# A change to a kernel

A Trainium2 kernel in raw Bass for eight cores. Each change is traced through the code before it is run; then its result is given, and at the end why.

## The inputs

From the reference program:

~~~python
D_MODEL = 2048
BATCH = 4
SEQ = 4096
DEPTH = 1
POOL_WIDTH = D_MODEL // 2
POOL_WINDOWS = (2, 4, 8, 16)
N_POOL_GROUPS = len(POOL_WINDOWS)
POOL_GROUP = POOL_WIDTH // N_POOL_GROUPS
CONV_WIDTH = D_MODEL // 2
CONV_KERNEL = 31
D_FF = ((8 * D_MODEL // 3 + 255) // 256) * 256
N_BRANCHES = 2
IN_WIDTH = POOL_WIDTH + 2 * CONV_WIDTH + N_BRANCHES * D_MODEL
FFN_RESIDUAL_WEIGHT = 0.5
EPS = 1e-6
kernel_name = "gated_pool_conformer_macaron_block"
def setup_inputs(seed: int = 0) -> dict:
    key = jax.random.key(seed)
    ks = jax.random.split(key, 24)
    f32 = jnp.float32
    def nrm(k, shape, fan_in, scale=1.0):
        return (jax.random.normal(k, shape, f32) * (scale * fan_in ** -0.5)).astype(f32)
    def gain(k, shape):
        return (1.0 + 0.02 * jax.random.normal(k, shape, f32)).astype(f32)
    L = DEPTH
    return {
        "x": jax.random.normal(ks[0], (BATCH, SEQ, D_MODEL), f32),
        "ffn1_norm": gain(ks[1], (L, D_MODEL)),
        "ffn1_w_in": nrm(ks[2], (L, D_MODEL, 2 * D_FF), D_MODEL),
        "ffn1_w_out": nrm(ks[3], (L, D_FF, D_MODEL), D_FF),
        "mix_norm": gain(ks[4], (L, D_MODEL)),
        "w_in": nrm(ks[5], (L, D_MODEL, IN_WIDTH), D_MODEL),
        "b_in": (0.02 * jax.random.normal(ks[6], (L, IN_WIDTH), f32)).astype(f32),
        "pool_w_grp": nrm(ks[7], (L, N_POOL_GROUPS, POOL_GROUP, POOL_GROUP), POOL_GROUP),
        "pool_scale": gain(ks[8], (L, POOL_WIDTH)),
        "pool_w_proj": nrm(ks[9], (L, POOL_WIDTH, D_MODEL), POOL_WIDTH),
        "conv_dw": nrm(ks[10], (L, CONV_KERNEL, CONV_WIDTH), CONV_KERNEL),
        "conv_b": (0.02 * jax.random.normal(ks[11], (L, CONV_WIDTH), f32)).astype(f32),
        "conv_ln_g": gain(ks[12], (L, CONV_WIDTH)),
        "conv_ln_b": (0.02 * jax.random.normal(ks[13], (L, CONV_WIDTH), f32)).astype(f32),
        "conv_w_proj": nrm(ks[14], (L, CONV_WIDTH, D_MODEL), CONV_WIDTH),
        "w_out": nrm(ks[15], (L, D_MODEL, D_MODEL), D_MODEL),
        "ffn2_norm": gain(ks[16], (L, D_MODEL)),
        "ffn2_w_in": nrm(ks[17], (L, D_MODEL, 2 * D_FF), D_MODEL),
        "ffn2_w_out": nrm(ks[18], (L, D_FF, D_MODEL), D_FF),
        "final_norm": gain(ks[19], (D_MODEL,)),
    }
~~~

## The kernel

This version passes the check below. Parts that the changes do not touch are left out, as marked.

~~~python
from collections import deque
from contextlib import ExitStack
import numpy as np
import concourse.bass as bass
import concourse.mybir as mybir
from concourse.bass_utils import run_bass_kernel_spmd
F32 = mybir.dt.float32
BF16 = mybir.dt.bfloat16
F16 = mybir.dt.float16
AF = mybir.ActivationFunctionType
ALU = mybir.AluOpType
D = 2048
DFF = 5632
NKD = D // 128
# ... lines 15 to 18 left out
TB = 1024
TA = TB + HALO
# ... lines 21 to 24 left out
KCONV = 31
INW = POOLW + 2 * CONVW + 2 * D
EPS = 1e-6
NBANK = 8
NRAW = 3
PE, ACT, DVE, POOL, SP = "tensor", "scalar", "vector", "gpsimd", "sync"
# ... lines 31 to 34 left out
C_NF = C_N3 + NKD
# ... lines 36 to 40 left out
C_CVK = C_LNB + 8
C_EPS = C_CVK + 8 * KCONV
# ... lines 43 to 47 left out
XB0 = 0
YB0 = 59136
CV0 = 116480
SM0 = 124800
TL0 = 132992
BIGB = 172544
class Buf:
    __slots__ = ("name", "w", "r", "alias")
    def __init__(self, name):
        self.name = name
        self.w = None
        self.r = []
        self.alias = ()
class Prog:
    def __init__(self, nc, stack):
        self.nc = nc
        self.stack = stack
        self.q = {e: [] for e in ENGS}
        self.sems = {}
        self.cnt = {}
        self.seen = {e: {} for e in ENGS}
        for e in ENGS:
            self.newsem(e)
    def newsem(self, key):
        self.sems[key] = self.stack.enter_context(self.nc.semaphore("s_" + str(key)))
        self.cnt[key] = 0
        return key
    def _deps(self, eng, reads, writes):
        need = {}
        def add(tok):
# ... lines 78 to 102 left out
    def op(self, eng, fn, reads=(), writes=(), semkey=None, incval=1):
        waits = self._deps(eng, reads, writes)
        key = semkey if semkey is not None else eng
# ... lines 106 to 108 left out
        sem = sems[key]
        def emit(e, waits=waits, fn=fn, sem=sem, incval=incval):
            for k, v in waits:
                e.wait_ge(sems[k], v)
            fn(e).then_inc(sem, incval)
# ... lines 114 to 120 left out
    def wait_for(self, eng, bufs):
        waits = self._deps(eng, bufs, ())
        sems = self.sems
        def emit(e, waits=waits):
            for k, v in waits:
                e.wait_ge(sems[k], v)
        self.q[eng].append(emit)
    def emit_all(self):
        with self.nc.Block() as block:
            for ename in ENGS:
                lst = self.q[ename]
# ... lines 132 to 137 left out
class Unit:
    __slots__ = ("ap", "bufs")
    def __init__(self, ap, bufs):
        self.ap, self.bufs = ap, bufs
class Weights:
    def __init__(self, P, raw, dr, plan, staged):
        self.P, self.raw, self.dr = P, raw, dr
        self.plan = plan
        self.staged = staged
        self.asked = []
        self.units = []
        self.pos = 0
        self.ends = []
        self.freed = 0
        self.gate = None
        self.half = [Buf(f"raw{i}") for i in range(2 * NRAW)]
        self.semk = {e: [P.newsem(f"raw{e}{i}") for i in range(2 * NRAW)] for e in (POOL, SP)}
    def fits(self, key):
        size = 2 if key[0].startswith("ffn") or key[0] == "w_in" else 1
        lo = self.pos + (self.pos % size)
        old = self.ends[self.freed - 1] if self.freed else 0
        return lo + size - old <= 2 * NRAW, lo, size
    def send(self, key):
        name, idx = key
        _, lo, size = self.fits(key)
# ... lines 163 to 167 left out
        dst = self.raw[:, 2048 * h:2048 * h + n]
        bufs = self.half[h:h + size]
        if name in self.staged:
            assert self.staged[name][idx].w is not None
            self.P.op(SP, lambda e: e.dma_start(out=dst, in_=src), reads=[self.staged[name][idx]], writes=bufs,
                      semkey=self.semk[SP][h], incval=16)
        else:
            if self.gate is not None and self.units:
                self.P.wait_for(POOL, self.gate)
                self.gate = None
            self.P.op(POOL, lambda e: e.dma_start(out=dst, in_=src), writes=bufs, semkey=self.semk[POOL][h],
# ... lines 179 to 185 left out
    def get(self, name, idx):
        n = len(self.asked)
        self.asked.append((name, idx))
        if self.plan is None:
            self.send((name, idx))
        else:
            assert self.plan[n] == (name, idx)
            self.pump()
            assert len(self.units) > n
        return self.units[n]
    def release(self, k=1):
        self.freed += k
        self.pump()
def emit_program(nc, st, dr, plan):
    P = Prog(nc, st)
    def sb(name, shape, dt):
        return st.enter_context(nc.sbuf_tensor(name, shape, dt))
    BIG = sb("BIG", [128, BIGB // 4], F32)
    CST = sb("CST", [128, NCST], F32)
    ONES = sb("ONES", [128, 128], F32)
    RS = [sb("RSA", [128, TA], F32), sb("RSB", [128, TB], F32)]
    LNT = sb("LNT", [128, TB], F32)
    UH = sb("UH", [128, 8, 16], F32)
    raw = sb("raw", [128, 4096 * NRAW], F16)
# ... lines 210 to 212 left out
    def region(name, lo, nbytes):
        assert lo + nbytes <= BIGB, name
        b = Buf(name)
        marks.append((lo, lo + nbytes, b))
        return b
    def view(lo, shape, dt):
        n = int(np.prod(shape))
        sz = 4 if dt is F32 else 2
        ap = BIG[:, lo // 4:(lo + n * sz) // 4]
        if dt is not F32:
            ap = ap.bitcast(dt)
        if len(shape) == 1:
            return ap
        if len(shape) == 2:
            return ap.rearrange("p (a b) -> p a b", b=shape[1])
        if len(shape) == 3:
            return ap.rearrange("p (a b c) -> p a b c", b=shape[1], c=shape[2])
        return ap.rearrange("p (a b c d) -> p a b c d", b=shape[1], c=shape[2], d=shape[3])
    class Half:
        pass
    HA, HB, HC = Half(), Half(), Half()
    HA.i, HA.T, HA.w, HA.np, HA.off = 0, TA, TA // 4, 2, HALO
    HB.i, HB.T, HB.w, HB.np, HB.off = 1, TB, TB // 2, 1, 0
    HC.i, HC.T, HC.w, HC.np, HC.off = 0, TB, TB // 2, 1, 0
    F11, F21, F22, FT4, FT1, FT2, FT3 = range(7)
    class Forms:
        def __init__(self, name, lo, w, np_):
            self.w, self.np = w, np_
            v = view(lo, (8, np_, 7 * w), BF16).rearrange("p k n (f w) -> p k n f w", w=w)
            self.v = [v[:, :, p] for p in range(np_)]
            self.b = [[[region(f"{name}{p}_{k}_{f}", lo + ((k * np_ + p) * 7 + f) * w * 2, w * 2)
                        for f in range(7)] for k in range(8)] for p in range(np_)]
        def rhs(self, f, k, p):
# ... lines 246 to 251 stand in the diff
    FX = Forms("FX", XB0, HB.w, 1)
    FY = Forms("FY", YB0, HB.w, 1)
    HMB = Forms("HMB", YB0, HB.w, 1)
    class Tile4:
        def __init__(self, name, lo, w):
            self.t = view(lo, (4, w), F32)
            self.b = [region(f"{name}q{i}", lo + i * w * 4, w * 4) for i in range(4)]
            self.w = w
            self.sem = P.newsem(name)
            self.sem2 = P.newsem(name + "g")
        def rows(self):
            return self.t.rearrange("p (m n) w -> p m (n w)", m=2)
    class Pair2:
        def __init__(self, tile, i):
            self.t, self.b = tile.t[:, 2 * i:2 * i + 2, :], tile.b[2 * i:2 * i + 2]
    UTA = [Tile4(f"uta{i}", lo, HA.w) for i, lo in
           enumerate([TL0 + 4224 * i for i in range(8)] + [YA0 + 59136, TL0 + 33792])]
# ... lines 269 to 278 stand in the diff
            self.t = view(lo, (n,) if m == 1 else (m, n), dt)
            self.b = region(name, lo, m * n * sz)
            self.sem = P.newsem(name) if sem else None
            self.n = n
    ROWP = [Row(f"rowp{i}", TL0 + 12672 + 8192 * i, TB, F32, 2) for i in range(2)]
    ROWX = [Row(f"rowx{i}", lo, TB, F32, 2) for i, lo in enumerate((SM0 - 8192, XB0 + 50944))]
    STG = [Row(f"stg{i}", 162048 + 2048 * i, TB, BF16) for i in range(4)]
    STGB = [[Row(f"stgb{i}", lo, TB, BF16) for i, lo in
             enumerate([XB0 + 49152 + 2048 * i for i in range(4)] + [166144, 168192])],
            [Row(f"stgc{i}", YB0 + 32768 + 2048 * i, TB, BF16) for i in range(6)]]
    GAB = [Row(f"gab{i}", lo, TB, BF16) for i, lo in enumerate((TL0 + 24576, TL0 + 26624, 164096, 170240))]
    PLO = [Row(f"plo{i}", lo, TB, BF16) for i, lo in enumerate((162048, 166144, 168192))]
    SQB = Row("sqb", TL0 + 32768, TB, sem=False)
# ... lines 292 to 298 left out
    for S, mx in enumerate(MXS):
# ... lines 300 to 319 left out
        lo = (TL0, TL0 + 16384)[S]
        mx.TMP = [Row(f"tmp{S}{i}", lo + 2048 * i, 512, sem=False) for i in range(4)]
        lo = (XB0 + 49152, TL0 + 24576)[S]
        mx.MP = [Row(f"mp{S}{i}", lo + 4096 * i, TB, sem=False) for i in range(2)]
# ... lines 324 to 327 left out
    SQ = [Row(f"sq{i}", TL0 + i * 2112, 528, sem=False) for i in range(8)]
# ... lines 329 to 331 left out
    for a in range(n):
        lo, hi, _ = marks[order[a]]
        for c in range(a + 1, n):
            l2, h2, b2 = marks[order[c]]
            if l2 >= hi:
                break
            al[order[a]].append(b2)
            al[order[c]].append(marks[order[a]][2])
    for i in range(n):
        marks[i][2].alias = tuple(al[i])
    b_stage = {nm: [Buf(f"{nm}_{i}") for i in range(24)] for nm in ("ffn1_o16", "ffn2_o16")}
    W = Weights(P, raw, dr, plan, b_stage)
    to_stage = deque([("ffn1", c * 8 + m) for c in range(3) for m in range(8)]
                     + [("ffn2", i) for i in range(24)])
    s_st = [P.newsem(f"st{i}") for i in range(6)]
# ... lines 347 to 352 stand in the diff
    b_CST = Buf("CST")
    b_ONES = Buf("ONES")
    b_UH = [Buf(f"UH{j}") for j in range(8)]
    b_bank = [Buf(f"bank{i}") for i in range(NBANK)]
    s_c = P.newsem("cload")
    s_x0 = [P.newsem(f"x0{i}") for i in range(9)]
    b_D = {}
    for nm in ("x", "X1", "X2", "out"):
        b_D[nm] = [[[Buf(f"{nm}{h}_{j}_{p}") for p in range(2)] for j in range(NKD)] for h in range(2)]
    b_GD = [[Buf(f"gd{S}_{j}") for j in range(8)] for S in range(2)]
    b_CD = [[Buf(f"cd{S}_{j}") for j in range(8)] for S in range(2)]
    s_mx = [P.newsem(f"mx{q}") for q in range(8)]
# ... lines 365 to 368 left out
    state = {"bank": 0, "tmp": 0, "stg": 0, "pe": 0.0, "dve": 0.0, "t": 0, "mxr": 0, "go": 0, "set": 0, "bg": 0.0,
# ... lines 370 to 372 left out
    bg = deque()
    slow = deque()
    hot = deque()
    between = deque()
    timed = []
    held = set()
    pending = set()
    late = deque()
    late4 = deque()
    early = deque()
    def nbank(hold=False):
        i = state["bank"]
        while i in held:
            i = (i + 1) % NBANK
        state["bank"] = (i + 1) % NBANK
        if hold:
            held.add(i)
        return i
# ... lines 391 to 394 left out
    def cst(c):
        return CST[:, c:c + 1]
    def vec(cost, fn, reads, writes):
        state["dve"] = max(state["dve"], state["pe"] - 3.0) + cost
        P.op(DVE, fn, reads=reads, writes=writes)
    def vt(cost, out, in0, in1, op, reads, writes):
        vec(cost, lambda e: e.tensor_tensor(out=out, in0=in0, in1=in1, op=op), reads, writes)
    def vs(cost, out, in0, scalar, in1, op0, op1, reads, writes):
        vec(cost, lambda e: e.scalar_tensor_tensor(out=out, in0=in0, scalar=scalar, in1=in1, op0=op0, op1=op1),
            reads, writes)
    def c1(n):
        return n / 960.0 + 0.16
    def c2(n):
        return n / 1920.0 + 0.1
    def act(out, in_, func, reads, writes, **kw):
        P.op(ACT, lambda e: e.activation(out=out, in_=in_, func=func, **kw), reads=reads, writes=writes)
    def dma(out, in_, reads, writes, sem):
        P.op(SP, lambda e: e.dma_start(out=out, in_=in_), reads=reads, writes=writes, semkey=sem, incval=16)
# ... lines 413 to 424 left out
    def flush(q):
        while q or timed:
            while q:
                q.popleft()()
                drain(between)
            if timed:
                timed.pop(0)[1]()
    def drain(q):
        while q:
            q.popleft()()
# ... lines 435 to 457 left out
        P.op(PE, fn, reads=reads, writes=[b_bank[bank]])
        state["pe"] += len(pairs) * (w / 2400.0 + 0.0025)
    def bk(bank, w):
        return banks[bank][:, 0:w]
    def ones_sum(rhs, rbufs, bank, w, start, stop):
        P.op(PE, lambda e: e.matmul(bk(bank, w), ONES[:], rhs, start=start, stop=stop),
             reads=rbufs + [b_ONES], writes=[b_bank[bank]])
        state["pe"] += 4 * w / 2400.0
    def rstd(bank, h, t0, w):
        rs = RS[h][:, t0:t0 + w]
        act(rs, bk(bank, w), AF.Sqrt, [b_bank[bank], b_CST], [b_RS[h]], bias=cst(C_EPS))
        vec(w * 6 / 960.0, lambda e: e.reciprocal(out=rs, in_=rs), [b_RS[h]], [b_RS[h]])
    def some_stats(h, gs):
        bks = []
# ... lines 472 to 474 left out
        for (t0, w), bank in zip(gs, bks):
            rstd(bank, h, t0, w)
            held.discard(bank)
    def all_stats(h, T):
        some_stats(h, groups(T))
    def groups(T):
        return [(i * (T // 4), T // 4) for i in range(4)] if T == TA else [(0, 512), (512, 512)]
    def stats_later(h, T, us, then=None):
        pending.add(h)
        def fin():
            all_stats(h, T)
            pending.discard(h)
            if then is not None:
                then()
# ... lines 489 to 508 stand in the diff
            self.n = 0
# ... lines 510 to 515 stand in the diff
                self.slot[n] = W.get(name, idx)
        def nxt(self, part):
            n = self.n + 1
            if n == self.stop:
                return
            if n >= len(self.lst):
                if self.follow is not None:
                    self.follow.sums(0, part)
                return
            self.sums(n, part)
        def sums(self, n, part):
            if part == 0:
                for m in range(n):
                    self.fetch(m)
                while len(self.lst[n]) == 2:
                    self.fetch(n)
                    n += 1
                self.fetch(n)
# ... lines 534 to 540 stand in the diff
        def plain(self):
            n = self.n
            self.fetch(n)
            self.n += 1
            return self.slot[n]
        def run(self, forms, jobs, first=False, hook=None):
# ... lines 547 to 562 stand in the diff
        bases = [0, 4] if np_ == 2 else [4 * state["set"]]
        if np_ == 1:
            state["set"] ^= 1
        for base in bases:
            if hook is None or base == bases[0]:
                held.update(range(base, base + 4))
# ... lines 569 to 575 stand in the diff
            base = bases[p]
            G, Z, K, V = range(base, base + 4)
            job = jobs[p]
            start = step < 2
            if first and start and (p == 0 or hook is None):
                part(p, step, range(nk - 1, nk), False, True)
            else:
                part(p, step, range(nk), start, True)
            run = (lambda fn: fn()) if wait is None else wait.append
            if step == 0:
                act(bk(K, w), bk(G, w), AF.Copy, [b_bank[G]], [b_bank[K]])
            elif step == 1:
                drain(early)
                act(job.t7, bk(Z, w), AF.Copy, [b_bank[Z]], [job.b7])
            elif step == 2:
                act(bk(V, w), bk(G, w), AF.Copy, [b_bank[G]], [b_bank[V]])
            elif step == 4:
                act(bk(Z, w), bk(V, w), AF.Copy, [b_bank[V]], [b_bank[Z]])
            elif step == 5:
                drain(late)
                vt(c1(2 * w), job.low, PSUM[:, G:G + 2, 0:w], job.t7.unsqueeze(1).to_broadcast([128, 2, w]), ALU.add,
                   [b_bank[G], b_bank[Z], job.b7], job.blow)
                if job.lower is not None:
                    if np_ == 1 or wait is not None:
                        run(lambda: job.lower())
                    else:
                        lows.append(job.lower)
                if p == np_ - 1:
# ... lines 604 to 612 stand in the diff
                elif step == 4:
                    nxt(1)
                    nxt(2)
            if 1 <= step <= 4 and late4:
                late4.popleft()()
            if np_ == 1 or step < 4:
                run_bg()
        def firsts(p):
            part(p, 0, range(nk - 1), True, False)
            part(p, 1, range(nk - 1), True, False)
        if hook is not None:
            for p in range(np_):
                held.update(range(bases[p], bases[p] + 4))
                if first and p == 0:
                    firsts(p)
                wait = []
                for step in range(7):
                    do(step, p, wait)
                hook(p)
                for fn in wait:
                    fn()
                held.difference_update(range(bases[p], bases[p] + 4))
        else:
# ... lines 636 to 641 left out
            for base in bases:
                held.difference_update(range(base, base + 4))
    def make_forms(forms, k, p):
        v, b = forms.v[p], forms.b[p][k]
        w = forms.w
        vt(c2(2 * w), v[:, k, FT1::2, :], v[:, k, FT3:F21:-4, :], v[:, k, F11::6, :], ALU.subtract,
           [b[FT3], b[F22], b[F11]], [b[FT1], b[FT3]])
        vt(c2(w), v[:, k, FT2, :], v[:, k, F22, :], v[:, k, FT1, :], ALU.subtract, [b[F22], b[FT1]], [b[FT2]])
        vt(c2(w), v[:, k, FT4, :], v[:, k, F21, :], v[:, k, FT2, :], ALU.subtract, [b[F21], b[FT2]], [b[FT4]])
    def top(forms, k, p):
        return forms.v[p][:, k, F11::6, :], [forms.b[p][k][F11], forms.b[p][k][FT3]]
    def bottom(forms, k, p):
        return forms.v[p][:, k, F21:F22 + 1, :], forms.b[p][k][F21:F22 + 1]
    class Job:
        def __init__(self, t, b, lower, upper):
            n = len(b)
            self.t7, self.b7 = t[:, n - 1, :], b[n - 1]
            self.low, self.blow = t[:, n - 2:n, :], b[n - 2:n]
            self.lower, self.upper = lower, upper
    def rs2(h, p, w):
        return RS[h][:, p * 2 * w:(p + 1) * 2 * w].rearrange("p (n w) -> p n w", w=w)
    def scale2(out, ob, in_, ib, h, p, w):
        vt(c1(2 * w), out, in_, rs2(h, p, w), ALU.mult, ib + [b_RS[h]], ob)
    class Ffn:
        def __init__(self, nm, h, hf, hid, src, dst, un=False):
            win, self.h, self.hf, self.hid, self.un = nm + "_w_in", h, hf, hid, un
            self.src, self.dst = src, dst
            A = h is HA
            if A:
                self.gt = [[UTA[4], UTA[5]], [UTA[6], UTA[7]]]
                self.up = [[Pair2(UTA[p], i) for p in range(2)] for i in range(2)]
            else:
                self.gt = [[UTB[2]], [UTB[3]]]
                self.up = [[Pair2(UTB[0], i)] for i in range(2)]
            lst = []
# ... lines 677 to 684 left out
        def chunk_in(self, c, lo=0, hi=None, hook=None, arm=False):
# ... lines 686 to 689 left out
            for i in range(lo, CHUNKS[c] if hi is None else hi):
                tg, tu = self.gt[self.i % 2], self.up[self.i % 2]
                self.i += 1
                def gate(p):
                    t, b = tg[p].t, tg[p].b
                    def upper(ps, pb):
                        if un:
                            scale2(t[:, 0:2, :], b[0:2], ps, pb, h.i, p, w)
                            late.append(lambda: act(t, t, AF.Silu, b, b))
                            late.append(lambda: late4.append(lambda: vt(c1(4 * w), tg[p].rows(), tg[p].rows(),
                                                    RS[h.i][:, p * 2 * w:(p + 1) * 2 * w].unsqueeze(1)
                                                    .to_broadcast([128, 2, 2 * w]), ALU.mult, b + [b_RS[h.i]], b)))
                        else:
                            act(t[:, 0:2, :], ps, AF.Silu, pb, b[0:2])
                            late.append(lambda: act(t[:, 2:4, :], t[:, 2:4, :], AF.Silu, b[2:4], b[2:4]))
                    def lower():
                        scale2(t[:, 2:4, :], b[2:4], t[:, 2:4, :], b[2:4], h.i, p, w)
                    return Job(t, b, lower if un else None, upper)
                def up(p):
                    u, g = tu[p], tg[p]
                    def lower():
                        while late4:
                            late4.popleft()()
                        out, ob = bottom(self.hid, i, p)
                        vs(c1(2 * w), out, u.t, 0.5, g.t[:, 2:4, :], ALU.mult, ALU.mult, u.b + g.b[2:4], ob)
                    def upper(ps, pb):
                        out, ob = top(self.hid, i, p)
                        vs(c1(2 * w), out, ps, 0.5, g.t[:, 0:2, :], ALU.mult, ALU.mult, pb + g.b[0:2], ob)
                        make_forms(self.hid, i, p)
# ... lines 719 to 726 left out
            drain(late)
            drain(late4)
        def xrows(self, nm, m, p):
            h = self.h
            d = dr[nm + "AB"[h.i]].rearrange("q (a m) t -> q a m t", a=2)
            return d[:, :, m, p * 2 * h.w:(p + 1) * 2 * h.w], [b_D[nm][h.i][m + 8 * a][p] for a in range(2)]
        def chunk_out(self, c, un=None, homes=None, stats=True, add=False):
            h = self.h
            w, np_ = h.w, h.np
            full = c == len(CHUNKS) - 1 and stats
            first = c == 0 and self.src != self.dst
            ut = UTA if h is HA else UTB
            grp = [ut[i:i + np_] for i in range(0, len(ut) - np_ + 1, np_)]
            if homes is not None:
                cts, xts = [[t] for t in homes], grp[1:4]
            elif full and h is HA:
                cts, xts = grp[0:3], grp[3:5]
            elif full:
                cts, xts = grp[0:3], grp[3:4]
            elif first or add:
                cts, xts = grp[0:2], grp[2:4]
            else:
                cts, xts = grp[2:4] + grp[0:2], []
            nm_in = self.src if first else self.dst
            def load_x(m):
                for p in range(np_):
                    t = xts[m % len(xts)][p]
                    ap, db = self.xrows(nm_in, m, p)
                    dma(t.rows(), ap, db, t.b, t.sem)
            def put(m, p, t):
                ap, db = self.xrows(self.dst, m, p)
                if xts:
                    dma(ap, t.rows(), t.b, db, t.sem)
                else:
                    P.op(POOL, lambda e: e.dma_start(out=ap, in_=t.rows(), accum_op=ALU.add),
                         reads=t.b, writes=db, semkey=t.sem2, incval=16)
            def job(m, p):
# ... lines 764 to 766 left out
                def lower():
                    vt(c1(2 * w), t.t[:, 2:4, :], t.t[:, 2:4, :], x.t[:, 2:4, :], ALU.add, b[2:4] + x.b[2:4], b[2:4])
                def upper(ps, pb):
# ... lines 770 to 789 left out
            def gain(p, m, t):
                F = (HMA, HMB)[h.i]
# ... lines 792 to 795 left out
            def square(p, a, m, t, x):
                rows = t.rows()[:, a, :]
                bt = t.b[2 * a:2 * a + 2]
                if len(xts) == 1:
                    xr, bx = SQB.t, [SQB.b]
                else:
                    xr, bx = x.rows()[:, a, :], x.b[2 * a:2 * a + 2]
                act(xr, rows, AF.Square, bt, bx)
                rs = RS[h.i][:, p * 2 * w:(p + 1) * 2 * w]
                if m == 0 and a == 0:
                    vec(c2(2 * w), lambda e: e.tensor_copy(out=rs, in_=xr), bx, [b_RS[h.i]])
                else:
                    vt(c1(2 * w), rs, rs, xr, ALU.add, bx + [b_RS[h.i]], [b_RS[h.i]])
            for m in range(len(xts)):
                load_x(m)
            lasts = [[], []]
            for m in range(8):
                self.u.run(self.hid, [job(m, p) for p in range(np_)], m == 0)
            drain(late)
            drain(late4)
            for fn in lasts[0]:
                fn()
# ... lines 818 to 823 stand in the diff
            vs(c1(2 * w), out, rows[a].rearrange("p (n w) -> p n w", w=w), cst(cg + k + 8 * a), rs2(h, p, w),
               ALU.mult, ALU.mult, rbufs + [b_RS[h], b_CST], ob)
        make_forms(forms, k, p)
    def gain_forms(forms, k, p, rows, rbufs, cg):
        w = forms.w
        for (out, ob), a in ((top(forms, k, p), 0), (bottom(forms, k, p), 1)):
            act(out, rows[a].rearrange("p (n w) -> p n w", w=w), AF.Copy, rbufs + [b_CST], ob, scale=cst(cg + k + 8 * a))
        make_forms(forms, k, p)
    def pair_rows(nm, h, k):
        return dr[nm + "AB"[h]].rearrange("q (a m) t -> q a m t", a=2)[:, :, k, :]
    def pair_load(nm, h, k, r):
        dma(r.t, pair_rows(nm, h, k), [b_D[nm][h][k + 8 * a][p] for a in range(2) for p in range(2)], [r.b], r.sem)
    def prep_stats(nm, h):
# ... lines 837 to 839 left out
        def add(k, a):
            r = ROWP[k % 2]
            rs, x = RS[h][:, 0:TB], r.t[:, a, :]
# ... lines 843 to 869 left out
    def prep_forms(nm, h, cg, forms, pace=0.0, tiles=None, ks=range(8), last=6.0):
# ... lines 871 to 877 left out
        for n in range(-1, N):
            def step(n=n):
# ... lines 880 to 889 left out
    LNV = ((CG.t[:, 0:TB], CG.b, CG.sem), (CC.t, CC.b, CC.sem))
    def conv_bg(S):
        cur = {}
        def load(j):
# ... lines 894 to 896 left out
            bufs = [b_GD[0][j]] + ([b_GD[1][j]] if S else [])
            if S == 0:
                dma(t.t, dr["GD0"][j], bufs, [t.b], t.sem)
            else:
                dma(t.t[:, 0:HALO], dr["GD0"][j][:, TB:TA], bufs, [t.b], t.sem)
                dma(t.t[:, HALO:HALO + TB], dr["GD1"][j], bufs, [t.b], t.sem)
# ... lines 903 to 922 left out
        def done(j):
            dma(dr["CD"][S, j], CC.t, [CC.b], [b_CD[S][j]], CC.sem)
# ... lines 925 to 936 left out
        def square_add(c, cb, sq, sb_):
            mu, q = RS[S][:, 0:TB], LNT[:]
            def add(acc, ab, src, b):
# ... lines 940 to 944 left out
            def first():
# ... lines 946 to 956 left out
        def again(n=0):
            if n < len(missed):
                t, b, sem = LNV[n % 2]
                dma(t, dr["CD"][S, missed[n]], [b_CD[S][missed[n]]], [b], sem)
                slow.appendleft(lambda: again(n + 1))
            if n:
                t, b, _ = LNV[(n - 1) % 2]
                for fn in square_add(t, b, t, b)[::-1]:
                    slow.appendleft(fn)
            else:
                idle(8.0)
# ... lines 968 to 993 left out
    def ln_bg(S):
        tiles = LNV if S else [(r.t, r.b, r.sem) for r in LNX]
        todo = slow if S else bg
        mu, q = RS[S][:, 0:TB], LNT[:]
        def load(j):
            t, b, sem = tiles[j % 2]
            dma(t, dr["CD"][S, j], [b_CD[S][j]], [b], sem)
        def use(j):
            t, b, _ = tiles[j % 2]
            vt(c1(TB), t, t, mu, ALU.subtract, [b, b_RS[S]], [b])
            vt(c1(TB), t, t, q, ALU.mult, [b, b_LNT], [b])
        def put(j):
            t, b, _ = tiles[j % 2]
# ... lines 1007 to 1027 left out
    def proj(ws, m, h, hb, t0, w, nk=NKD, kw=128):
        bank = nbank()
# ... lines 1030 to 1033 left out
        lst = [("w_in", j, 8) for j in range(8)]
# ... lines 1035 to 1038 left out
    def mix_a(S, U, ready, hook):
        mx = MXS[S]
        F, h = (HMA, HMB)[S], (HA, HB)[S]
        w, np_ = h.w, h.np
        T = h.T
# ... lines 1044 to 1046 left out
        lo = 0 if S == 0 else HALO
# ... lines 1048 to 1050 left out
            def job(p):
                t = head.popleft() if head else rot("t", tiles)
                r = t.rows()
                def lower():
                    scale2(t.t[:, 2:4, :], t.b[2:4], t.t[:, 2:4, :], t.b[2:4], S, p, w)
                    if fin_lower is not None:
                        early.append(lambda: fin_lower(p, r[:, 1, :], t.b[2:4]))
                def upper(ps, pb):
                    scale2(t.t[:, 0:2, :], t.b[0:2], ps, pb, S, p, w)
                    early.append(lambda: fin_upper(p, r[:, 0, :], t.b[0:2]))
                    if both is not None:
                        early.append(lambda: both(p, r, t.b))
                return Job(t.t, t.b, lower, upper)
            return [job(p) for p in range(np_)]
        for j in range(8):
# ... lines 1066 to 1068 left out
            def both(p, r, b, j=j, go=go):
                a, z = span(p)
                def fin():
                    vs(c1(2 * w), go.t[:, lo + a:lo + z], r[:, 1, :], cst(C_BIN + 8 + j), r[:, 0, :], ALU.add, ALU.mult,
                       b + [b_CST], [go.b])
                    if p == np_ - 1:
                        dma(dr[f"GD{S}"][j], go.t[:, lo:lo + T], [go.b], [b_GD[S][j]], go.sem)
# ... lines 1076 to 1102 left out
        def u_unit(b):
            drain(hot)
# ... lines 1105 to 1122 left out
        def gates(i, col, nm, bufs):
            st = [rot("stg", STG) for _ in range(2)]
            def put(m):
                j, s = 2 * i + m, st[m]
                def fn(p, r, rb):
# ... lines 1128 to 1131 left out
                    if p == np_ - 1:
                        dma(dr[nm][S, j], s.t, [s.b], [bufs[S][j]], s.sem)
                return fn
            U.run(F, pair(put(0), put(1)))
        def grp(gi):
            drain(hot)
# ... lines 1138 to 1142 left out
            for m in range(2):
# ... lines 1144 to 1149 left out
                dma(dr["MXD"][S][:, j, :], mr.t, [mr.b], [b_MXD[S][j]], mr.sem)
# ... lines 1151 to 1161 left out
        drain(early)
# ... lines 1163 to 1167 left out
    def staged(t, nm, S, bufs, j):
        src = dr[nm][S, j] if nm != "MD" else dr[nm][j]
        dma(t.t, src, [bufs[j]], [t.b], t.sem)
        return t
    def pool_proj(S):
        mx = MXS[S]
        live = {j: staged(GAB[j % 4], "GA", S, b_GA[S], j) for j in range(3)}
        for cb in range(8):
            ws = W.get("pool_w_proj", cb)
            for m in range(2):
# ... lines 1178 to 1188 left out
                dma(dr["MD"][j], o.t, [o.b], [b_MD[j]], o.sem)
            W.release()
    def mix_b(S, with_pool, then=None):
# ... lines 1192 to 1199 left out
        for cb in range(8):
            wp = W.get("pool_w_proj", cb) if with_pool else None
            ws = W.get("conv_w_proj", cb)
            for m in range(2):
# ... lines 1204 to 1207 left out
                for s in range(2):
                    sl = slice(s * 512, (s + 1) * 512)
                    if with_pool:
                        bank = proj(wp, m, mx.MX, mx.b_MX, s * 512, 512, 8, 256)
# ... lines 1212 to 1217 left out
                    bank = proj(ws, m, mx.CN, mx.b_CN, s * 512, 512, 8, 256)
# ... lines 1219 to 1225 left out
        def load(j):
            t = mx.MR[j % len(mx.MR)]
            dma(t.t, x1[:, j, off:off + TB], b_D["X1"][S][j], [t.b], t.sem)
            return t
        rows = {j: load(j) for j in range(2)}
        for j in range(NKD):
            ws = W.get("w_out", j)
# ... lines 1233 to 1235 left out
            bks = [nbank(True) for _ in range(2)]
# ... lines 1237 to 1248 left out
            dma(dr["X2" + "AB"[S]][:, j, :], r.t, [r.b], b_D["X2"][S][j], r.sem)
            rs = RS[S][:, 0:TB]
# ... lines 1251 to 1256 left out
    class _V:
        def __init__(self, r):
            self.t, self.b, self.sem = r.t[:, 0:TB], r.b, r.sem
    MR2 = [_V(CG), _V(CC)]
    def final_bg(h):
        x2, rs = dr["X2" + "AB"[h]], RS[h][:, 0:TB]
        def load(k):
            r = MR2[k % 2]
            dma(r.t, x2[:, k, :], b_D["X2"][h][k], [r.b], r.sem)
        def square(k):
            r = MR2[k % 2]
            act(r.t, r.t, AF.Square, [r.b], [r.b])
# ... lines 1269 to 1274 left out
        def norm(k):
            r = MR2[k % 2]
            vs(c1(TB), r.t, r.t, cst(C_NF + k), rs, ALU.mult, ALU.mult, [r.b, b_RS[h], b_CST], [r.b])
            dma(dr["out" + "AB"[h]][:, k, :], r.t, [r.b], b_D["out"][h][k], r.sem)
# ... lines 1279 to 1305 left out
    PIECES = ((0, 4), (8, 12), (4, 8), (12, 16))
    xp = [(p, lo, hi) for p in range(2) for lo, hi in PIECES]
    xp[7:] = [(1, 12, 15), (1, 15, 16)]
    for i, (p, lo, hi) in enumerate(xp):
        dma(view(x0_at[p][lo], (hi - lo, 528), F32), dr["xA"][:, lo:hi, p * 528:(p + 1) * 528], [], b_X0[p][lo:hi],
            s_x0[i])
    W.gate = b_X0[1]
    F = Ffn("ffn1", HA, HFA, HIA, "x", "X1", un=True)
    F.u.begin()
    for B in (2, 3, 6, 7):
        P.op(PE, lambda e, B=B: e.matmul(bk(B, 264), ONES[:], CST[:, 0:264], start=True, stop=True),
             reads=[b_ONES, b_CST], writes=[b_bank[B]])
# ... lines 1318 to 1325 left out
    def x_tiles(i):
        lo, hi = PIECES[i]
        return [(k, SQ[4 * (i % 2) + k - lo]) for k in range(lo, hi)]
    def x_prep(p, i):
        lo, hi = PIECES[i]
# ... lines 1331 to 1366 left out
        F.chunk_in(c, hook=x_stats if c == 0 else None)
# ... lines 1368 to 1370 left out
        F.chunk_out(c, un=C_N2)
    prep_stats("x", 1)
    FB = Ffn("ffn1", HB, FY, FX, "x", "X1")
# ... lines 1374 to 1378 left out
    F = FB
    for c in range(3):
        state["ffn"] = c < 2
        F.chunk_in(c, arm=c == 0)
# ... lines 1383 to 1385 left out
        F.chunk_out(c, un=C_N2)
# ... lines 1387 to 1399 left out
    F = Ffn("ffn2", HC, FX, FY, "X2", "X2")
    F.u.begin()
    for c in range(2):
        F.u.stop = (21 if c == 0 else 43) + 1 if c else None
        F.chunk_in(c)
        F.chunk_out(c, add=c == 1)
    F.u.stop = None
    need_cn(1)
    mix_b(1, False)
    stats_later(1, TB, 30.0)
    F.u.begin()
    F.chunk_in(2)
    run_timed(1)
    prep_forms("X2", 1, C_N3, FX, 5.0, [ROWX[(0, 1, 0, 1, 0, 1, 0, 0)[k]] for k in range(8)])
    FB = Ffn("ffn2", HB, FX, FY, "X2", "X2")
    F.u.follow = FB.u
    F.chunk_out(2, stats=False, add=True)
    flush(bg)
    final_bg(0)
# ... lines 1419 to 1436 stand in the diff
SHAPES = {
    "ffn1_w_in": (44, 4096), "ffn2_w_in": (44, 4096), "w_in": (28, 4096), "w_out": (16, 2048),
    "pool_w_grp": (4, 512), "pool_w_proj": (8, 2048), "conv_w_proj": (8, 2048),
}
def build_nc(plan):
    nc = bass.Bass("TRN2", target_bir_lowering=False)
    dr = {}
    def din(name, shape):
        dr[name] = nc.dram_tensor(name, list(shape), F32, kind="ExternalInput").ap()
    def dint(name, shape, dt=F32):
        dr[name] = nc.dram_tensor(name, list(shape), dt, kind="Internal").ap()
# ... lines 1448 to 1454 left out
        for c, np_ in enumerate(CHUNKS):
            din(f"{nm}{c}", (8, 128, 4 * np_ * 128))
            parts += [dr[f"{nm}{c}"][m] for m in range(8)]
        dr[nm] = parts
        dr[nm[0:4] + "_o16"] = []
        for c, np_ in enumerate(CHUNKS):
# ... lines 1461 to 1473 left out
    for h in "AB":
        dr["out" + h] = nc.dram_tensor("out" + h, [128, NKD, TB], F32, kind="ExternalOutput").ap()
# ... lines 1476 to 1501 left out
def quads(w, kpairs, mpairs):
    K, M = w.shape
# ... lines 1504 to 1518 left out
        for c, np_ in enumerate(CHUNKS):
# ... lines 1520 to 1528 left out
    for lo, n in ((0, 4), (24, 8), (40, 8)):
# ... lines 1530 to 1557 left out
def kernel(**inputs):
    if "nc" not in _NC_CACHE:
        _, plan = build_nc(None)
# ... lines 1561 to 1569 left out
~~~

## The check

Each version is built for the chip and then run in the instruction-level simulator with its race detector on. The run must end, and the outputs must be finite and agree with the reference within bounds. A version can fail by a data race, a semaphore race, a deadlock, NaN or inf, wrong values, a read of memory that it has not written, or a refusal by the build. The simulator fills memory that was never written with NaN and refuses most reads of bytes that still belong to an earlier tile. The race detector takes semaphore waits and drains, with what follows from them, as order. Queue order serves between TensorE's matmuls and transposes, except in the row-tile case below; on another engine it does not order a compute instruction's write after an earlier compute instruction's read, whatever the distance. It also counts as data races, when nothing orders them, two engines on one PSUM bank and 32-partition quadrant, reads included; two matmuls from different row tiles of one tiling mode into one bank and quadrant; and two Pool instructions in which different Q7 cores both read or both write the same 16 partitions, the cores being counted from each operand's start partition. A wait on an engine's compute instruction covers its earlier compute instructions. Most reads of SBUF or PSUM bytes last written under another tensor's name are refused, padding included.

## Change 1, to the kernel above

~~~diff
--- before.py
+++ after.py
@@ -246,6 +246,13 @@
             return self.v[p][:, k, f, :]
         def buf(self, f, k, p):
             return self.b[p][k][f]
+    class Cols:
+        def __init__(self, forms, lo, hi):
+            self.f, self.lo, self.hi, self.w = forms, lo, hi, hi - lo
+        def rhs(self, f, k, p):
+            return self.f.v[p][:, k, f, self.lo:self.hi]
+        def buf(self, f, k, p):
+            return self.f.b[p][k][f]
     HFA = Forms("HFA", XA0, HA.w, 2)
     HIA = Forms("HIA", YA0, HA.w, 2)
     HMA = Forms("HMA", XA0, HA.w, 2)
@@ -269,10 +276,12 @@
     UTB = [Tile4(f"utb{i}", TL0 + 8192 * i, HB.w) for i in range(4)]
     XTX = [Tile4(f"xtx{i}", XB0 + i * 8192, HB.w) for i in range(7)]
     class Sums:
-        def __init__(self, name, lo):
-            self.v = view(lo, (4, 1024), F16)
-            self.b = [region(f"{name}{q}", lo + 2048 * q, 2048) for q in range(4)]
-    SM = Sums("sm", SM0)
+        def __init__(self, v, b):
+            self.v, self.b = v, b
+    def sums_at(name, lo):
+        v = view(lo, (4, 1024), F16)
+        return Sums([v[:, q, :] for q in range(4)], [region(f"{name}{q}", lo + 2048 * q, 2048) for q in range(4)])
+    SM, SM2 = sums_at("sm", SM0), sums_at("sn", CV0)
     class Row:
         def __init__(self, name, lo, n, dt=F32, m=1, sem=True):
             sz = 4 if dt is F32 else 2
@@ -347,6 +356,10 @@
     b_st = [Buf(f"st{i}") for i in range(6)]
     b_RS = [Buf("RSA"), Buf("RSB")]
     b_LNT = Buf("LNT")
+    SM3 = Sums([t[:, 512 * i:512 * (i + 1)].bitcast(F16) for t in (RS[0], LNT) for i in range(2)],
+               [b for b in (b_RS[0], b_LNT) for i in range(2)])
+    b_OUT = [[[Buf(f"o{m}_{a}_{s}") for s in range(2)] for a in range(2)] for m in range(8)]
+    s_out = [P.newsem(f"out{i}") for i in range(4)]
     for i in range(2):
         MXS[1].CN.append(RS[0][:, 512 * i:512 * (i + 1)].bitcast(BF16))
         MXS[1].b_CN.append(b_RS[0])
@@ -489,20 +502,20 @@
         later(us, fin)
     PRODUCTS = ((("raw", 0), F11, 0), (("sum", 2), FT3, 1), (("sum", 1), FT2, 0), (("raw", 1), F21, 2),
                 (("sum", 0), FT1, 3), (("raw", 3), FT4, 0), (("sum", 3), F22, 3))
-    def make_sums(ws, nk, part):
+    def make_sums(ws, nk, part, sm):
         L = nk * 128
         q = ws.ap.rearrange("p (q l) -> p q l", q=4)
         rb = ws.bufs
-        s = SM.v[:, :, 0:L]
-        b = SM.b
+        s = [v[:, 0:L] for v in sm.v]
+        b = sm.b
         if part == 0:
-            vt(c2(L), s[:, 2, :], q[:, 0, :], q[:, 2, :], ALU.subtract, rb, [b[2]])
+            vt(c2(L), s[2], q[:, 0, :], q[:, 2, :], ALU.subtract, rb, [b[2]])
         elif part == 1:
-            vt(c2(L), s[:, 0, :], q[:, 2, :], q[:, 3, :], ALU.add, rb, [b[0]])
+            vt(c2(L), s[0], q[:, 2, :], q[:, 3, :], ALU.add, rb, [b[0]])
         elif part == 2:
-            vt(c2(L), s[:, 1, :], s[:, 0, :], q[:, 0, :], ALU.subtract, rb + [b[0]], [b[1]])
+            vt(c2(L), s[1], s[0], q[:, 0, :], ALU.subtract, rb + [b[0]], [b[1]])
         else:
-            vt(c2(L), s[:, 3, :], q[:, 1, :], s[:, 1, :], ALU.subtract, rb + [b[1]], [b[3]])
+            vt(c2(L), s[3], q[:, 1, :], s[1], ALU.subtract, rb + [b[1]], [b[3]])
     class Units:
         def __init__(self, lst):
             self.lst = lst
@@ -510,6 +523,7 @@
             self.slot = {}
             self.stop = None
             self.follow = None
+            self.alt = {}
         def fetch(self, n):
             if n not in self.slot:
                 name, idx = self.lst[n][:2]
@@ -534,7 +548,7 @@
             else:
                 while len(self.lst[n]) == 2:
                     n += 1
-            make_sums(self.slot[n], self.lst[n][2], part)
+            make_sums(self.slot[n], self.lst[n][2], part, self.alt.get(n, SM))
         def begin(self):
             for part in range(3):
                 self.sums(self.n, part)
@@ -547,16 +561,20 @@
             n = self.n
             nk = self.lst[n][2]
             ws = self.slot[n]
-            wino(ws, nk, forms, jobs, self.nxt, first, hook)
+            wino(ws, nk, forms, jobs, self.alt.get(n, SM), self.nxt, first, hook)
             self.n += 1
+            if n not in self.alt:
+                W.release()
+            drain(between)
+        def again(self, n, forms, jobs):
+            wino(self.slot[n], self.lst[n][2], forms, jobs, self.alt[n], None, False, None)
             W.release()
-            drain(between)
         def arm(self, forms):
             ws = self.slot[self.n]
             k = 0
             for B in (2, 3, 6, 7):
                 mms(B, forms.w, [(ws.ap[:, 0:128], forms.rhs(F11, k, 0))], ws.bufs + [forms.buf(F11, k, 0)], True, True)
-    def wino(ws, nk, forms, jobs, nxt, first, hook):
+    def wino(ws, nk, forms, jobs, sm, nxt, first, hook):
         w = forms.w
         raw4 = ws.ap.rearrange("p (q l) -> p q l", q=4)
         np_ = len(jobs)
@@ -569,7 +587,7 @@
         lows = deque()
         def part(p, step, ks, start, stop):
             (kind, a), f, bi = PRODUCTS[step]
-            A, rb = (raw4[:, a, :], ws.bufs) if kind == "raw" else (SM.v[:, a, :], [SM.b[a]])
+            A, rb = (raw4[:, a, :], ws.bufs) if kind == "raw" else (sm.v[a], [sm.b[a]])
             mms(bases[p] + bi, w, [(A[:, k * 128:(k + 1) * 128], forms.rhs(f, k, p)) for k in ks],
                 rb + [forms.buf(f, k, p) for k in ks], start, stop)
         def do(step, p, wait=None):
@@ -604,9 +622,11 @@
                     drain(lows)
             elif step == 6:
                 run(lambda: job.upper(PSUM[:, K:K + 2, 0:w], [b_bank[K], b_bank[V]]))
-            if p == 0 and step == 0:
-                make_sums(ws, nk, 3)
-            if p == np_ - 1:
+            if p == 0 and step == 0 and nxt is not None:
+                make_sums(ws, nk, 3, sm)
+            if p == np_ - 1 and nxt is None and step == 2:
+                drain(late)
+            elif p == np_ - 1 and nxt is not None:
                 if step == 2:
                     drain(late)
                     nxt(0)
@@ -818,6 +838,77 @@
             late4.extend(lasts[1])
             if un is None:
                 drain(late4)
+        def chunk_last(self, c, homes, xts, cut):
+            h, w, u = self.h, self.h.w, self.u
+            rs = RS[h.i][:, 0:TB].rearrange("p (n w) -> p n w", w=w)
+            n0 = u.n + 5
+            u.alt = {n0: SM, n0 + 1: SM2, n0 + 2: SM3}
+            def load_x(m):
+                t = xts[m % 3]
+                ap, db = self.xrows(self.dst, m, 0)
+                dma(t.rows(), ap, db, t.b, t.sem)
+            def job(m, lo, hi):
+                t, x = homes[m], xts[m % 3]
+                b = t.b
+                n = 2 * (hi - lo)
+                def pick(v, a):
+                    return v.t[:, 2 * a:2 * a + 2, lo:hi]
+                def lower():
+                    vt(c1(n), pick(t, 1), pick(t, 1), pick(x, 1), ALU.add, b[2:4] + x.b[2:4], b[2:4])
+                def square(a):
+                    bx = x.b[2 * a:2 * a + 2]
+                    act(pick(x, a), pick(t, a), AF.Square, b[2 * a:2 * a + 2], bx)
+                    r = rs[:, :, lo:hi]
+                    if m == 0 and a == 0:
+                        vec(c2(n), lambda e: e.tensor_copy(out=r, in_=pick(x, a)), bx, [b_RS[h.i]])
+                    else:
+                        vt(c1(n), r, r, pick(x, a), ALU.add, bx + [b_RS[h.i]], [b_RS[h.i]])
+                    if a == 1 and m + 3 < 8:
+                        load_x(m + 3)
+                def upper(ps, pb):
+                    vt(c1(n), pick(t, 0), ps, pick(x, 0), ALU.add, pb + x.b[0:2], b[0:2])
+                    late4.extend([lambda: square(0), lambda: square(1)])
+                return Job(t.t[:, :, lo:hi], b, lower, upper)
+            def stats(lo, hi):
+                if state["bank"] % 4 < 2:
+                    state["bank"] = 4 * state["set"] + 2
+                bks = [nbank(True) for _ in range(2)]
+                for i in range(2):
+                    ones_sum(rs[:, i, lo:hi], [b_RS[h.i]], bks[i], hi - lo, True, True)
+                for i in range(2):
+                    act(rs[:, i, lo:hi], bk(bks[i], hi - lo), AF.Sqrt, [b_bank[bks[i]], b_CST], [b_RS[h.i]], bias=cst(C_EPS))
+                vec((hi - lo) * 12 / 960.0, lambda e: e.reciprocal(out=rs[:, :, lo:hi], in_=rs[:, :, lo:hi]),
+                    [b_RS[h.i]], [b_RS[h.i]])
+                held.difference_update(bks)
+            def norm(m, a, lo, hi):
+                t = homes[m]
+                v, bt, k = t.t[:, 2 * a:2 * a + 2, lo:hi], t.b[2 * a:2 * a + 2], m + 8 * a
+                vs(c1(2 * (hi - lo)), v, v, cst(C_NF + k), rs[:, :, lo:hi], ALU.mult, ALU.mult,
+                   bt + [b_RS[h.i], b_CST], bt)
+                o = dr["out" + "AB"[h.i]][:, k, :].rearrange("p (n w) -> p n w", w=w)[:, :, lo:hi]
+                dma(o, v, bt, [b_OUT[m][a][lo > 0]], s_out[m % 4])
+            for m in range(3):
+                load_x(m)
+            for m in range(5):
+                u.run(self.hid, [job(m, 0, w)], m == 0)
+            for m in range(5, 8):
+                u.run(Cols(self.hid, 0, cut), [job(m, 0, cut)])
+            drain(late)
+            drain(late4)
+            for m in range(5, 8):
+                u.again(n0 + m - 5, Cols(self.hid, cut, w), [job(m, cut, w)])
+                if m == 5:
+                    stats(0, cut)
+                    for j in range(8):
+                        for a in range(2):
+                            bg.append(lambda j=j, a=a: norm(j, a, 0, cut))
+            drain(late)
+            drain(late4)
+            stats(cut, w)
+            flush(bg)
+            for m in range(8):
+                for a in range(2):
+                    norm(m, a, cut, w)
     def norm_forms(forms, k, p, rows, rbufs, cg, h):
         w = forms.w
         for (out, ob), a in ((top(forms, k, p), 0), (bottom(forms, k, p), 1)):
@@ -1419,18 +1510,11 @@
     F = FB
     for c in range(3):
         F.chunk_in(c)
-        homes = XTX + [UTB[0]] if c == 2 else None
-        F.chunk_out(c, homes=homes, add=True)
+        if c < 2:
+            F.chunk_out(c, add=True)
     flush(bg)
-    all_stats(1, TB)
-    for m in range(8):
-        for a in range(2):
-            t = homes[m]
-            rows, bt = t.rows()[:, a, :], t.b[2 * a:2 * a + 2]
-            k = m + 8 * a
-            vs(c1(TB), rows, rows, cst(C_NF + k), RS[1][:, 0:TB], ALU.mult, ALU.mult, bt + [b_RS[1], b_CST], bt)
-            dma(dr["outB"][:, k, :], rows, bt, b_D["out"][1][k], t.sem)
-    P.wait_for(SP, [b for h in b_D["out"] for row in h for b in row])
+    F.chunk_last(2, XTX + [UTB[0]], UTB[1:4], 192)
+    P.wait_for(SP, [b for row in b_D["out"][0] for b in row] + [b for r in b_OUT for a in r for b in a])
     if plan is not None:
         P.emit_all()
     return W.asked
~~~

### Trace

1. Hunks in order.
 - `Cols`: a column window over a `Forms`, with `rhs` sliced and `buf` the parent's.
 - `Sums` now takes lists of views and Bufs. `SM` stays at SM0; `SM2` is new at CV0.
 - `SM3` lies over RS[0] and LNT as F16. `b_OUT` has 8×2×2 Bufs. `s_out` has four semaphores.
 - `make_sums` takes `sm`. `Units` gets `alt` and `again`, and `run` withholds `W.release()` for units in `alt`.
 - `wino` takes `sm`, and `nxt` may be None.
 - `chunk_last` is new: 5 full-width units, 3 units on columns 0:192, then the same 3 on 192:512, with two statistics and two norm passes.
 - The ending calls `chunk_last`, and the final SP wait changes.

2. Does SM2 fit? FY spans YB0 = 59136 plus 8·7·512·2 = 57344, ending at 116480 = CV0. SM2 ends at 116480 + 8192 = 124672, below SM0 = 124800. Any other tenant of CV0 is found through `marks`, since `sums_at` calls `region`. No corruption here.

3. Is SM3 legal, and does it destroy live data? RS[0] is 1056 fp32 wide, and slices 0:512 and 512:1024 each become 1024 F16; LNT is 1024 fp32. L = nk·128, and these chunks use 8 pairs at most, so L ≤ 1024. RS[0] serves `final_bg(0)`, whose items were queued into background work; `flush(bg)` stands before `chunk_last`. Sums for n0+2 are made during run n0+1, later still. The two halves of RS[0] share `b_RS[0]`, which only makes the tracking coarser.

4. Do the sums of the three postponed units survive? `alt` maps n0→SM, n0+1→SM2, n0+2→SM3. Run n0 prepares n0+1 into SM2; run n0+1 prepares n0+2 into SM3; part 3 is made at step 0 of each run, because there `nxt is not None`. Run n0+2 finds `n >= len(self.lst)` with `follow` None and prepares nothing. SM still holds n0's sums when `again(n0, ...)` begins.

5. Can the weight ring hold them? The keys start with `ffn`, so each takes two of 2·NRAW = 6 halves. While n0+2 is fetched, units up to n0−1 are released and n0, n0+1, n0+2 occupy six halves. `lo + size - old <= 6` holds. `again` releases three times in order, and the request order is unchanged, so the plan matches. No deadlock.

6. x tiles: m uses xts[m % 3]. m=0,1,2 are loaded at once; square(1) of m loads m+3 for m ≤ 4. Middle trip m=2 loads 5 into xts[2]; m=4's squares pop during run 5 and load 7 into xts[1]. For m=5..7 the first pass squares only columns 0:192 into x, so x columns 192:512 are intact for `again`, and no further load overwrites them.

7. Statistics: m=0 copies full-width squares into rs, and later trips add. After the first pass of m=7, `drain(late4)` completes columns 0:192. `again` for m=5 leaves its squares in `late4`; `stats(0, cut)` touches columns 0:192 only, and those squares later add to 192:512. The second `stats` follows another drain. The values come out right.

8. PSUM: `wino` uses banks base..base+3, and `stats` takes two through `nbank(True)`. Each write names `b_bank`, and the prior wino's upper reads were issued before `stats`. Widths 192 and 320 fit a bank. The engines meet only through tracked Bufs. The closing line is `reads=rbufs + [b_ONES], writes=[b_bank[bank]]`.

9. Operand shapes: `Job(t.t[:, :, lo:hi], ...)` gives n = 4, so t7 is quarter 3 and low is quarters 2:4, as before. `norm` uses [128, 2, n] for all tensor operands. DVE instructions have one PSUM input at most. Legal.

10. Now the output semaphores. `dma(o, v, bt, [b_OUT[m][a][lo > 0]], s_out[m % 4])`. For s_out[0], the first pass issues (0,0), (0,1), (4,0), (4,1), with tokens 16, 32, 48, 64. Does anything make one complete before the next is issued? Each writes its own `b_OUT` Buf, and each reads a different pair `t.b[2a:2a+2]`. SP waits only for DVE's norm of that pair. No line waits for DMA (0,0) before (0,1), and all four may be in flight. The Trainium skill on DMA states that completion is not FIFO per issuing engine and that two DMAs in flight sharing a semaphore can satisfy an earlier count with the later one's increments.

11. Is an intermediate count waited on? The home Bufs cover whole quarters, not column windows. `norm(0, 0, 192, 512)` writes `bt = homes[0].b[0:2]`, which DMA (0,0) of the first pass reads with token s_out[0] ≥ 16. Thus DVE waits for 16 while (0,1), (4,0) and (4,1) may be supplying increments. The same holds for s_out[1] to s_out[3]. Background norms of m=6 or 7 issued before the corresponding `again` job would make ACT or DVE wait on counts of `s_out` too; the pacing of `run_bg` is left out.

12. Could this have been harmless in the removed ending? There both `a` DMAs of one home shared t.sem, but nobody wrote those Bufs again; the only wait was SP's final one, which needs the total count. Here a writer follows, so the intermediate value becomes a real wait. The body of `_deps` (78 to 102) is left out; `e.wait_ge(sems[k], v)` shows value waits. A `_deps` that replaced a DMA token by the latest count would close this, but no printed line shows that.

13. Final wait: `b_D["out"][0]` rows and all `b_OUT` Bufs reach the full totals. That end is sound.

14. Ranking: sums, weights, statistics and banks close. The one fault is s_out shared by concurrent DMAs with waits at 16, 32, 48 and 64 in the second norm pass. The byte ranges themselves differ (0:192 read, 192:512 written), so no data race on those columns is implied. The forecast is a semaphore race, with the unseen `_deps` as the main doubt.

Verdict before the run: it fails with a semaphore race (chance of passing: 23 in 100).

### Result

The version failed with a semaphore race.

~~~text
SemaphoreRace: DVE (I-43497) waits for semaphore $234 s_out0 >= 16, which can be met by SP (I-46739) (incremented it to 16) and also by SP (I-46757) (incremented it to 64): on hardware the wait may pass after either.
~~~

## Trying a fix

Steps 10 and 11 found this fault: `s_out0` serves four first-pass DMAs in flight together. I-46739 brings it to 16 and I-46757 to 64, while DVE I-43497 waits for 16. Each home pair needs its own semaphore across both passes; the homes' existing ones nearly suffice.

~~~diff
--- before.py
+++ after.py
@@ -360,5 +360,5 @@
                [b for b in (b_RS[0], b_LNT) for i in range(2)])
     b_OUT = [[[Buf(f"o{m}_{a}_{s}") for s in range(2)] for a in range(2)] for m in range(8)]
-    s_out = [P.newsem(f"out{i}") for i in range(4)]
+    s_out = P.newsem("out")
     for i in range(2):
         MXS[1].CN.append(RS[0][:, 512 * i:512 * (i + 1)].bitcast(BF16))
@@ -887,5 +887,6 @@
                    bt + [b_RS[h.i], b_CST], bt)
                 o = dr["out" + "AB"[h.i]][:, k, :].rearrange("p (n w) -> p n w", w=w)[:, :, lo:hi]
-                dma(o, v, bt, [b_OUT[m][a][lo > 0]], s_out[m % 4])
+                sem = t.sem if a == 0 else (s_out if m == 7 else t.sem2)
+                dma(o, v, bt, [b_OUT[m][a][lo > 0]], sem)
             for m in range(3):
                 load_x(m)
~~~

Each pair now has one semaphore, and its second DMA follows a norm that waited for its first, so no two increments compete. `UTB[0].sem2` also served Pool DMAs, hence `s_out` for that pair. Three semaphores fewer are allocated, so their limit is no new risk. Remaining doubts are left-out uses of the `XTX` semaphores and a second fault hidden behind this race; both seem small. Chance of passing: 83 in 100.

The patched version gave wrong values.

~~~text
output 0 (4, 4096, 2048): relative error 2.688e-02 (under 2e-2 is asked for); farthest at (0, 4020, 1830): 1.9666330814361572 for 0.5916844606399536
~~~

### A second try, on top of the first

The semaphore race is gone; a fault that it hid now shows. Feature 1830 is row 14, so m = 6, a = 1; position 4020 likely means half B, column 436 of the second 512. `wino` copies bank G into K and V on ACT, then accumulates there without a start, which needs written bits over all columns. `stats(0, cut)`, after `again` for m = 5, picks the next set's K and V. Its starting matmuls clear the bank's bits and set only 192, as the Trainium skill on PSUM describes. `again` for m = 6 is 320 wide, so columns 192:320, originally 384:512, lose the copied sums. Column 436 lies there. The change's bank choice set this off. A repair must keep narrow starts out of K and V; G and Z begin with a start themselves.

~~~diff
--- before.py
+++ after.py
@@ -871,6 +871,5 @@
                 return Job(t.t[:, :, lo:hi], b, lower, upper)
             def stats(lo, hi):
-                if state["bank"] % 4 < 2:
-                    state["bank"] = 4 * state["set"] + 2
+                state["bank"] = 4 * state["set"]
                 bks = [nbank(True) for _ in range(2)]
                 for i in range(2):
~~~

The statistics now take G and Z of the next set, whose steps 0 and 1 start afresh, so K and V keep bits set over 512 columns. `b_bank` orders the square-root reads before those starts, so no new race or deadlock is expected. No buffer or semaphore count changes. The wrong column and row match this fault closely; the remaining risk is a further wrong value, or a bank still held by left-out code. Chance of passing: 90 in 100.

The patched version passed the check.

The last run confirms both patches together. The first was also run alone, and gave wrong values with no race reported; the second was not run alone. The patched version was not run on a chip. Both faults are cured. The next unit's first start in G and Z now waits for the statistics' square roots, an overlap the change's bank choice kept. "Each home pair needs its own semaphore" is too strong: a wait for the total alone is sound. "A repair must keep narrow starts out of K and V" is too strong as well: a later start over the full width, such as `arm` issues, would set the bits again before the copies. That `stats` "picks the next set's K and V" is likely only: `state["bank"]` rests on left-out lines. The printed test does make the first bank that it looks at a K or V of one of the two sets, and the row and column of the error point to the next set.

## Why change 1 failed

First fault: DMAs in flight together on one semaphore can fill an earlier count for each other, as the Trainium skill on DMA states. Before the change only SP's wait for the full total followed them; the second norm pass added writers, and its Bufs cover whole quarters.

Second fault: a start clears the written bits of the whole bank in the quadrants it touches and sets only its own columns; a later matmul without a start overwrites where the bit is clear. The Trainium skill on PSUM states this. ACT's copies into K and V set no bits. Before the change the printed half-B units and their statistics were 512 columns wide, so bits left by an earlier start covered every later sum. Narrow statistics in K or V before a wider unit broke that.

On a chip the first wait passing early harms nothing: the DMA reads columns 0:192 and the norm writes 192:512. The cleared bits would give wrong values there too. No chip run is shown.

The trace in hindsight. Steps 10 and 11 decided the first run. The result settles step 12's doubt: the left-out `_deps` does not turn the token into the latest count. Step 14's remark that the bytes differ holds.

Steps 7 and 8 missed the second fault, and step 14 repeats them. "The values come out right" followed only the squares, and "The engines meet only through tracked Bufs" leaves out the written bits, which no Buf carries. That widths 192 and 320 fit a bank was not enough: the sums in K and V also need bits over all 320 columns.

Step 11's remark on ACT or DVE waiting in `again` for m = 6 or 7 rests on the left-out pacing and was not tested alone. In step 3, the bound of 8 pairs rests on left-out `CHUNKS`.

To carry over. When a change makes a second pass over parts of a buffer that DMAs from a first pass still read, check whether whole-buffer tracking makes it wait on an intermediate count of a semaphore that several unordered DMAs share. When a change narrows matmuls that start, check each bank in which a later matmul without a start must add to what is there: its written bits have to be set over every column of that sum.
